# A change to a kernel

A Trainium2 kernel in Tile. Each change is traced through the code before it is run; then its result is given, and at the end why.

## The inputs

From the reference program:

~~~python
D_MODEL = 1024
BATCH = 1
SEQ = 512
DEPTH = 1
DEC_BATCH = 8
DEC_SEQ = 16
PAST_LEN = 512
CHUNK = 64
Q_BLOCK = 128
N_HEADS = D_MODEL // 128
QK_NOPE = 64
QK_ROPE = 32
V_DIM = 64
KV_LORA = D_MODEL // 4
Q_LORA = 3 * KV_LORA
CONV_CH = D_MODEL // 2
CONV_W = 31
D_FF = 4 * D_MODEL
PLE_DIM = 256
ROPE_THETA = 10000.0
RMS_EPS = 1e-6
LN_EPS = 1e-5
SM_SCALE = (QK_NOPE + QK_ROPE) ** -0.5
NEG_INF = -1e30
OFF_KV = Q_LORA
OFF_KR = OFF_KV + KV_LORA
OFF_CONV = OFF_KR + QK_ROPE
OFF_GATE = OFF_CONV + 2 * CONV_CH
IN_W = OFF_GATE + 2 * D_MODEL
kernel_name = 'mla_conformer_parallel_stream_encoder_step'
_drawn_inputs = setup_inputs
def setup_inputs(seed: int = 0) -> dict:
    key = jax.random.key(seed)
    ks = jax.random.split(key, 32)
    f32 = jnp.float32
    L = DEPTH
    def nrm(k, shape, scale):
        return jax.random.normal(k, shape, f32) * scale
    def gain(k, n):
        return 1.0 + 0.1 * jax.random.normal(k, (L, n), f32)
    return {
        'x_prompt': nrm(ks[0], (BATCH, SEQ, D_MODEL), 1.0),
        'x_sample': nrm(ks[1], (DEC_BATCH, DEC_SEQ, D_MODEL), 1.0),
        'p_prompt': nrm(ks[2], (L, BATCH, SEQ, PLE_DIM), 1.0),
        'p_sample': nrm(ks[3], (L, DEC_BATCH, DEC_SEQ, PLE_DIM), 1.0),
        'cache_kv_latent': nrm(ks[4], (L, DEC_BATCH, PAST_LEN, KV_LORA), 1.0),
        'cache_k_rope': nrm(ks[5], (L, DEC_BATCH, PAST_LEN, QK_ROPE), 1.0),
        'cache_conv': nrm(ks[6], (L, DEC_BATCH, CONV_W - 1, CONV_CH), 0.5),
        'norm_mix_g': gain(ks[7], D_MODEL),
        'w_in': nrm(ks[8], (L, D_MODEL, IN_W), D_MODEL ** -0.5),
        'q_norm_g': gain(ks[9], Q_LORA),
        'w_uq': nrm(ks[10], (L, Q_LORA, N_HEADS, QK_NOPE + QK_ROPE), Q_LORA ** -0.5),
        'kv_norm_g': gain(ks[11], KV_LORA),
        'w_uk': nrm(ks[12], (L, KV_LORA, N_HEADS, QK_NOPE), KV_LORA ** -0.5),
        'w_uv': nrm(ks[13], (L, KV_LORA, N_HEADS, V_DIM), KV_LORA ** -0.5),
        'w_attn_out': nrm(ks[14], (L, N_HEADS * V_DIM, D_MODEL), (N_HEADS * V_DIM) ** -0.5),
        'conv_w': nrm(ks[15], (L, CONV_W, CONV_CH), CONV_W ** -0.5),
        'conv_b': nrm(ks[16], (L, CONV_CH), 0.01),
        'conv_ln_g': gain(ks[17], CONV_CH),
        'conv_ln_b': nrm(ks[18], (L, CONV_CH), 0.01),
        'w_conv_out': nrm(ks[19], (L, CONV_CH, D_MODEL), CONV_CH ** -0.5),
        'w_out': nrm(ks[20], (L, D_MODEL, D_MODEL), D_MODEL ** -0.5),
        'norm_ffn_g': gain(ks[21], D_MODEL),
        'w_ff_up': nrm(ks[22], (L, D_MODEL, D_FF), D_MODEL ** -0.5),
        'w_ff_down': nrm(ks[23], (L, D_FF, D_MODEL), D_FF ** -0.5),
        'ple_norm_g': gain(ks[24], D_MODEL),
        'w_ple_gate': nrm(ks[25], (L, D_MODEL, D_MODEL), D_MODEL ** -0.5),
        'w_ple_proj': nrm(ks[26], (L, PLE_DIM, D_MODEL), PLE_DIM ** -0.5),
        'final_norm_g': 1.0 + 0.1 * jax.random.normal(ks[27], (D_MODEL,), f32),
    }
def setup_inputs(seed=0):
    import zlib
    import numpy as np
    out = dict(_drawn_inputs(seed))
    spreads = {}
    factors = {'cache_k_rope': 2.779,
     'q_norm_g': 8.0,
     'conv_b': 8.0,
     'conv_ln_b': 8.0,
     'ple_norm_g': 4.638}
    for name, (base, spread) in spreads.items():
        noise = np.random.default_rng([zlib.crc32(name.encode()), seed]).standard_normal(out[name].shape)
        drawn = base * np.exp(spread * noise) if base else spread * noise
        out[name] = __import__('jax').numpy.asarray(drawn.astype(out[name].dtype))
    for name, factor in factors.items():
        out[name] = (out[name] * factor).astype(out[name].dtype)
    return out
~~~

## The kernel

This version passes the check below. Parts that the changes do not touch are left out, as marked.

~~~python
from contextlib import ExitStack
import concourse.bass as bass
import concourse.tile as tile
from concourse import mybir
from concourse.masks import make_identity
from concourse._compat import with_exitstack
F32 = mybir.dt.float32
F32R = mybir.dt.float32r
AF = mybir.ActivationFunctionType
ALU = mybir.AluOpType
AX = mybir.AxisListType
P = 128
D = 1024
NP_ = 512
NB = 8
NQ = 16
NS = NB * NQ
T = NP_ + NS
HT = T // 2
NT = T // P
H = 8
DN = 64
DR = 32
HALF = DR // 2
C = 256
QL = 768
CC = 512
W = 31
HIST = W - 1
FF = 4096
PLE = 256
EPS = 1e-6
LN_EPS = 1e-5
SM_SCALE = 96 ** -0.5
NEG = -1e30
# ... lines 36 to 41 stand in the diff
        self.free_ = [f"{prefix}{i}" for i in range(n)]
        self.tag = {}
    def get(self, shape, name, dt=F32):
        tag = self.free_.pop(0)
        t = self.pool.tile(shape, dt, tag=tag, name=name)
        self.tag[id(t)] = (tag, t)
        return t
    def free(self, *ts):
        for t in ts:
            self.free_.append(self.tag.pop(id(t))[0])
@with_exitstack
def encoder_step_kernel(ctx: ExitStack, tc: tile.TileContext, a: dict, o: dict):
    nc = tc.nc
    cpool = ctx.enter_context(tc.tile_pool(name="cpool", bufs=1))
    qpool = ctx.enter_context(tc.tile_pool(name="qpool", bufs=1))
    wraw = ctx.enter_context(tc.tile_pool(name="wraw", bufs=3))
# ... lines 58 to 65 stand in the diff
        return tpool.tile(shape, dt, tag="t", name=name)
# ... lines 67 to 73 stand in the diff
        return ap.rearrange("p (s n) -> p s n", s=2)
    vec = cpool.tile([P, NCOLS], F32, name="vec")
    nc.scalar.dma_start(vec, a["vec"])
    ident = cpool.tile([P, P], F32, name="ident")
    make_identity(nc, ident)
    ones = cpool.tile([P, P], F32, name="ones")
    nc.gpsimd.memset(ones, 1.0)
    pw = cpool.tile([P, 2], F32, name="pw")
    nc.gpsimd.memset(pw[:, 0:1], -0.5)
    nc.gpsimd.memset(pw[:, 1:2], -1.0)
    def col(base, i):
        return vec[:, base + i : base + i + 1]
    jobs = []
# ... lines 87 to 110 left out
    ready = []
    pos = [0]
    def prep():
        if pos[0] >= len(jobs):
            return
        src, cols, nm = jobs[pos[0]]
        pos[0] += 1
        raw = wraw.tile([P, 1024], F32, tag="raw", name=f"raw_{nm}")
        nc.sync.dma_start(raw[:, :cols], src)
        hi = wspl.tile([P, 1024], F32R, tag="hi", name=f"hi_{nm}")
        nc.scalar.activation(hi[:, :cols], raw[:, :cols], AF.Identity)
# ... lines 122 to 137 stand in the diff
    def split(hi, lo, src, g=None):
        if g is None:
            nc.scalar.activation(hi, src, AF.Identity)
            nc.vector.tensor_tensor(out=lo, in0=src, in1=hi.bitcast(F32), op=ALU.subtract)
        else:
            nc.scalar.activation(hi, src, AF.Identity, scale=g)
            nc.vector.scalar_tensor_tensor(
                out=lo, in0=src, scalar=g, in1=hi.bitcast(F32), op0=ALU.mult, op1=ALU.subtract
            )
    def colsum(src, name):
        ps = mm_ps(name)
        for s in range(2):
            nc.tensor.matmul(ps[:, s, :HT], ones, src[:, s * HT : (s + 1) * HT], start=True, stop=True)
        return ps
    def tok_sum(src, name):
        ps = s_ps(name)
        for t in range(NT):
            nc.tensor.matmul(ps[:, t : t + 1], src[:, t * P : (t + 1) * P], ones[:, 0:1], start=True, stop=True)
        return ps[:, :NT]
    def small(name):
# ... lines 158 to 170 stand in the diff
            in0=ident[:, None, :].to_broadcast([P, NT, P]),
            in1=r[:, :, None].to_broadcast([P, NT, P]),
            op=ALU.mult,
        )
        ps = colsum(dg, f"psb_{name}")
        nc.scalar.activation(v2(out), halves(ps), AF.Copy)
    def sqsum(acc, src, first, name):
        if first:
            nc.scalar.activation(acc, src, AF.Square)
        else:
            sq = tmp([P, T], name)
            nc.scalar.activation(sq, src, AF.Square)
            nc.gpsimd.tensor_tensor(out=acc, in0=acc, in1=sq, op=ALU.add)
    def sqsum_ps(acc, ps, first, name):
        if first:
            nc.scalar.activation(v2(acc), halves(ps), AF.Square)
        else:
            sq = tmp([P, T], name)
            nc.scalar.activation(v2(sq), halves(ps), AF.Square)
            nc.gpsimd.tensor_tensor(out=acc, in0=acc, in1=sq, op=ALU.add)
    def big(name):
        t = [[Q.get([P, 4, T], f"{name}{p}{i}", F32R) for i in range(2)] for p in "hl"]
        return t, [(t[0][k // 4][:, k % 4, :], t[1][k // 4][:, k % 4, :]) for k in range(8)]
# ... lines 194 to 226 stand in the diff
        nc.gpsimd.tensor_tensor(out=uP[:, ct, HIST:], in0=ga[:, :NP_], in1=gb[:, :NP_], op=ALU.mult)
        nc.gpsimd.tensor_tensor(
            out=uS[:, ct, :, HIST:],
            in0=ga[:, NP_:].rearrange("p (b q) -> p b q", b=NB),
# ... lines 231 to 236 stand in the diff
        for ct in range(4):
            for j in range(W):
                wj = col(CW, ct * W + j)
                for dst, src in (
                    (acc[:, ct, :NP_], uP[:, ct, j : j + NP_]),
                    (
                        acc[:, ct, NP_:].rearrange("p (b q) -> p b q", b=NB),
                        uS[:, ct, :, j : j + NQ],
                    ),
                ):
                    if j == 0:
                        nc.vector.tensor_scalar(
                            out=dst, in0=src, scalar1=wj, scalar2=col(CB, ct), op0=ALU.mult, op1=ALU.add
                        )
                    else:
                        nc.vector.scalar_tensor_tensor(
                            out=dst, in0=src, scalar=wj, in1=dst, op0=ALU.mult, op1=ALU.add
                        )
# ... lines 255 to 301 stand in the diff
        o2 = tmp([P, T], f"o2_{name}")
        t1 = tmp([P, T], f"t1_{name}")
        t2 = tmp([P, T], f"t2_{name}")
        nc.gpsimd.tensor_tensor(out=o1[:n], in0=xa, in1=cs, op=ALU.mult)
        nc.vector.tensor_tensor(out=t1[:n], in0=xb, in1=sn, op=ALU.mult)
        nc.vector.tensor_tensor(out=o1[:n], in0=o1[:n], in1=t1[:n], op=ALU.subtract)
        nc.gpsimd.tensor_tensor(out=o2[:n], in0=xb, in1=cs, op=ALU.mult)
        nc.vector.tensor_tensor(out=t2[:n], in0=xa, in1=sn, op=ALU.mult)
        nc.vector.tensor_tensor(out=o2[:n], in0=o2[:n], in1=t2[:n], op=ALU.add)
        return o1, o2
    o1, o2 = rope_pair(kra[:HALF], krb[:HALF], HALF, "k")
# ... lines 313 to 346 stand in the diff
            nc.scalar.dma_start(
                qT[h // 4][64 + i * HALF : 64 + (i + 1) * HALF, h % 4, :], ot[h * HALF : (h + 1) * HALF]
            )
    for m in range(4):
        ps = mm_ps(f"qn{m}")
        gemm(ps, blocks(slab(), range(6)), cq)
        for j in range(2):
            h = 2 * m + j
            nc.vector.tensor_tensor(
                out=v2(qT[h // 4][:DN, h % 4, :]),
                in0=ps[j * DN : (j + 1) * DN, :, :HT],
                in1=v2(cbc[j * DN : (j + 1) * DN]),
                op=ALU.mult,
            )
        taps(4)
# ... lines 362 to 370 stand in the diff
            nc.vector.tensor_tensor(out=v2(g_), in0=halves(ps), in1=v2(r1), op=ALU.mult)
            nc.scalar.activation(ap[m], g_, AF.Sigmoid)
            taps(6)
        return t, ap
    sc_t, sc = gate("sc")
# ... lines 376 to 408 stand in the diff
        for i in range(2):
            m = 2 * j + i
            ps = mm_ps(f"co{m}")
# ... lines 412 to 419 stand in the diff
            ps = s_ps(f"qlat{ct}{g}")
            for i in range(4):
                h = 4 * g + i
                nc.tensor.matmul(
                    ps[:, i * NS : (i + 1) * NS],
                    wuk[:, h, ct * P : (ct + 1) * P],
                    qT[g][:DN, i, NP_:],
# ... lines 427 to 435 left out
    wq = Q.get([P, 2560], "wuv_qrs")
# ... lines 437 to 439 left out
    for g in range(2):
        nc.gpsimd.tensor_copy(
            qrs[64:96, :, 4 * g : 4 * g + 4, :],
            qT[g][64:96, :, NP_:].rearrange("p h (b q) -> p b h q", b=NB),
        )
    oT = []
    def softmax(p_ap, s_ap, n, name):
        nm = spool.tile([P, 1], F32, tag="nm", name=f"nm_{name}")
        nc.vector.tensor_reduce(nm, s_ap, axis=AX.X, op=ALU.max, negate=True)
        rs = spool.tile([P, 1], F32, tag="rs", name=f"rs_{name}")
        nc.scalar.activation(p_ap, s_ap, AF.Exp, bias=nm, scale=1.0, accum_out=rs)
        ri = spool.tile([P, 1], F32, tag="ri", name=f"ri_{name}")
        nc.vector.reciprocal(ri, rs)
# ... lines 453 to 468 stand in the diff
            for ct in range(2)
# ... lines 470 to 476 stand in the diff
        for i, (w_, x_, xn) in enumerate(chunks):
            nc.tensor.matmul(ps[:, 0, :], w_, x_, start=i == 0, stop=i == 2)
# ... lines 479 to 497 stand in the diff
                    po[:, ct * P : (ct + 1) * P],
                    latb[:, k, ct * P : (ct + 1) * P],
                    pT[:, k * P : (k + 1) * P],
                    start=k == 0,
                    stop=False,
                )
            nc.tensor.matmul(
# ... lines 505 to 514 stand in the diff
        for h in range(H):
            for ct in range(2):
                nc.tensor.matmul(
                    po[(h % 2) * 64 : (h % 2) * 64 + 64, (h // 2) * P : (h // 2 + 1) * P],
                    wuv[:, ct, h * 64 : (h + 1) * 64],
                    olat[:, ct, h, :],
                    start=ct == 0,
# ... lines 522 to 573 stand in the diff
        for g in range(2):
            nc.gpsimd.tensor_copy(kT[g][64:96], KR[64:96, None, :NP_].to_broadcast([32, 4, NP_]))
        ukh, ukl = slab()
        uvh, uvl = slab()
        passes = ((0, 0), (0, 1), (1, 0))
        for m in range(4):
            ps = s_ps(f"kn{m}")
            for ct in range(2):
                for n_, (i, j) in enumerate(passes):
                    w_ = (ukh, ukl)[i]
                    nc.tensor.matmul(
                        ps,
                        w_[:, (m * 2 + ct) * P : (m * 2 + ct + 1) * P],
                        latHL[:, j, ct, :],
                        start=ct == 0 and n_ == 0,
                        stop=ct == 1 and n_ == 2,
                    )
            for j in range(2):
                h = 2 * m + j
                nc.scalar.activation(kT[h // 4][:DN, h % 4, :], ps[j * DN : (j + 1) * DN, :], AF.Copy)
        vT.append(Q.get([P, 4, H * 64], "vT"))
        for t in range(4):
            ps = s_ps(f"v{t}")
            for ct in range(2):
                for n_, (i, j) in enumerate(passes):
                    w_ = (uvh, uvl)[i]
                    nc.tensor.matmul(
                        ps,
                        latHL[:, j, ct, t * P : (t + 1) * P],
                        w_[:, ct * 512 : (ct + 1) * 512],
                        start=ct == 0 and n_ == 0,
                        stop=ct == 1 and n_ == 2,
# ... lines 606 to 626 stand in the diff
        sl = slab()
        for i in range(2):
            m = 2 * j + i
            ps = mm_ps(f"ao{m}")
            gemm(ps, blocks(sl, range(4 * i, 4 * i + 4)), ot)
            nc.vector.tensor_tensor(out=v2(sa[m]), in0=halves(ps), in1=v2(sa[m]), op=ALU.mult)
            nc.vector.tensor_tensor(out=sa[m], in0=sa[m], in1=sc[m], op=ALU.add)
            split(mg[m][0], mg[m][1], sa[m])
    Q.free(*oT, *sa_t, *sc_t)
# ... lines 636 to 638 left out
    ssum = tmp([P, T], "ssum2")
    for m in range(8):
        xt = tmp([P, T], f"xr{m}")
        nc.sync.dma_start(xt, a["xT"][m * P : (m + 1) * P, :])
        ps = mm_ps(f"wo{m}")
        gemm(ps, blocks(slab(), range(8)), mg)
        nc.vector.tensor_tensor(out=v2(x2[m]), in0=halves(ps), in1=v2(xt), op=ALU.add)
        split(h2[m][0], h2[m][1], x2[m], col(G_FFN, m))
# ... lines 647 to 653 stand in the diff
    chunks = {}
    ssum = None
    for c in range(9):
        if c < 8:
            hi, lo = (Q.get([P, 4, T], f"f{s}{c}", F32R) for s in "hl")
            chunks[c] = (hi, lo)
            for j in range(4):
                ps = mm_ps(f"up{c}_{j}")
                gemm(ps, blocks(slab(), range(8)), h2)
# ... lines 663 to 669 left out
        if c > 0:
            hi, lo = chunks.pop(c - 1)
            xs = [(hi[:, k, :], lo[:, k, :]) for k in range(4)]
            if c == 8:
                h3_t, h3 = big("h3")
                ssum = tmp([P, T], "ssum3")
            for j in range(4):
                sl = slab()
                for i in range(2):
# ... lines 679 to 685 left out
                    if c == 8:
                        nc.vector.tensor_tensor(out=ac[m], in0=ac[m], in1=r2, op=ALU.mult)
                        nc.vector.tensor_tensor(out=x2[m], in0=ac[m], in1=x2[m], op=ALU.add)
                        split(h3[m][0], h3[m][1], x2[m], col(G_PLE, m))
                        sqsum(ssum, x2[m], m == 0, f"sq3{m}")
            Q.free(hi, lo)
    R.free(r2)
    Q.free(*ac_t)
    pe = Q.get([P, 2, T], "pT")
    nc.scalar.dma_start(pe, a["pT"])
    pl = Q.get([P, 4, T], "pHL", F32R)
# ... lines 697 to 715 stand in the diff
    spread(r4, rstd(ssum, D, EPS, "r4", 0), "r4")
    for m in range(8):
        nc.vector.scalar_tensor_tensor(
            out=x2[m], in0=x2[m], scalar=col(G_FIN, m), in1=r4, op0=ALU.mult, op1=ALU.mult
        )
        nc.sync.dma_start(o["y"][m * P : (m + 1) * P, :], x2[m])
_OUTS = {
    "y": (D, T),
    "lat": (C, T),
# ... lines 725 to 728 left out
def _layout(i):
# ... lines 730 to 742 left out
    lat = f["cache_kv_latent"][0]
# ... lines 744 to 790 left out
    pos = np.concatenate([np.arange(NP_), np.tile(512 + np.arange(NQ), NB)]).astype(np.float32)
    inv = np.float32(10000.0) ** (-np.arange(HALF, dtype=np.float32) / np.float32(HALF))
    ang = (pos[None, :] * inv[:, None]).astype(np.float32)
    a["rope"] = np.stack([np.tile(np.cos(ang), (H, 1)), np.tile(np.sin(ang), (H, 1))], 1).astype(np.float32)
    return a
def kernel(**inputs):
# ... lines 797 to 816 left out
    y, lat, kr = g["y"].T, g["lat"].T, g["kr"].T
# ... lines 818 to 829 left out
~~~

## The check

Each version is built for the chip and then run in the instruction-level simulator with its race detector on. The run must end, and the outputs must be finite and agree with the reference within bounds. A version can fail by a data race, a semaphore race, a deadlock, NaN or inf, wrong values, a read of memory that it has not written, or a refusal by the build. The simulator fills memory that was never written with NaN and refuses most reads of bytes that still belong to an earlier tile. Tile gives a tile its slot at its first write; tiles of one tag take their slots in the order in which the code first writes them, while other ready work may be reordered; a deadlock over slots is found when the kernel is built. The race detector takes semaphore waits and drains, with what follows from them, as order. Queue order serves between TensorE's matmuls and transposes, except in the row-tile case below; on another engine it does not order a compute instruction's write after an earlier compute instruction's read, whatever the distance. It also counts as data races, when nothing orders them, two engines on one PSUM bank and 32-partition quadrant, reads included; two matmuls from different row tiles of one tiling mode into one bank and quadrant; and two Pool instructions in which different Q7 cores both read or both write the same 16 partitions, the cores being counted from each operand's start partition. A wait on an engine's compute instruction covers its earlier compute instructions. Most reads of SBUF or PSUM bytes last written under another tensor's name are refused, padding included.

## Change 1, to the kernel above

~~~diff
--- before.py
+++ after.py
@@ -36,6 +36,8 @@
 G_MIX, G_Q, G_KV, G_FFN, G_PLE, G_FIN = 0, 8, 14, 16, 24, 32
 LN_G, LN_B, CB, CW = 40, 44, 48, 52
 NCOLS = CW + 4 * W
+FAST = 300
+SLOW = 120
 class Slots:
     def __init__(self, pool, prefix, n, cols):
         self.pool, self.prefix, self.cols = pool, prefix, cols
@@ -58,8 +60,7 @@
     wspl = ctx.enter_context(tc.tile_pool(name="wspl", bufs=3))
     tpool = ctx.enter_context(tc.tile_pool(name="tpool", bufs=9))
     spool = ctx.enter_context(tc.tile_pool(name="spool", bufs=4))
-    psm = ctx.enter_context(tc.tile_pool(name="psm", bufs=2, space=bass.MemoryType.PSUM))
-    pss = ctx.enter_context(tc.tile_pool(name="pss", bufs=4, space=bass.MemoryType.PSUM))
+    psm = ctx.enter_context(tc.tile_pool(name="psm", bufs=4, space=bass.MemoryType.PSUM))
     Q = Slots(qpool, "q", 14, 2560)
     R = Slots(cpool, "r", 2, 640)
     def tmp(shape, name, dt=F32):
@@ -67,7 +68,7 @@
     def mm_ps(name):
         return psm.tile([P, 2, 512], F32, tag="mm", name=name)
     def s_ps(name):
-        return pss.tile([P, 512], F32, tag="s", name=name)
+        return mm_ps(name)[:, 0, :]
     def halves(ps, m=P):
         return ps[:m, :, :HT]
     def v2(ap):
@@ -122,16 +123,28 @@
         lo = wspl.tile([P, 1024], F32R, tag="lo", name=f"lo_{nm}")
         nc.vector.tensor_tensor(out=lo[:, :cols], in0=raw[:, :cols], in1=hi[:, :cols].bitcast(F32), op=ALU.subtract)
         ready.append((hi, lo))
-    def slab():
-        while len(ready) < 2 and pos[0] < len(jobs):
+    def slab(ahead=2):
+        while len(ready) < ahead and pos[0] < len(jobs):
             prep()
         return ready.pop(0)
-    def gemm(ps, ws, xs, m=P):
+    later = []
+    def after(n, fn):
+        later.append([n, fn])
+    def tick():
+        for p_ in later:
+            p_[0] -= 1
+        due = [p_ for p_ in later if p_[0] <= 0]
+        later[:] = [p_ for p_ in later if p_[0] > 0]
+        for _, fn in due:
+            fn()
+    def gemm(ps, ws, xs, m=P, first=True, last=True):
         n = len(ws)
         for k, ((wh, wl), (xh, xl)) in enumerate(zip(ws, xs)):
-            for w_, x_, st, sp in ((wh, xh, k == 0, False), (wh, xl, False, False), (wl, xh, False, k == n - 1)):
+            for w_, x_, st, sp in ((wh, xh, first and k == 0, False), (wh, xl, False, False), (wl, xh, False, last and k == n - 1)):
                 for s in range(2):
                     nc.tensor.matmul(ps[:m, s, :HT], w_, x_[:, s * HT : (s + 1) * HT], start=st, stop=sp)
+        if last:
+            tick()
     def blocks(sl, idx, m=P):
         hi, lo = sl
         return [(hi[:, i * m : (i + 1) * m], lo[:, i * m : (i + 1) * m]) for i in idx]
@@ -158,13 +171,19 @@
         return spool.tile([P, NT], F32, tag="st", name=name)
     def vpow(out, in_, which):
         nc.gpsimd.tensor_tensor(out=out, in0=in_, in1=pw[:, which : which + 1].to_broadcast([P, NT]), op=ALU.pow)
-    def rstd(ssum, width, eps, name, which=0):
+    def rstd(*args, **kw):
+        with tc.high_priority(offset=FAST):
+            return rstd_(*args, **kw)
+    def rstd_(ssum, width, eps, name, which=0, out=None):
         ps = tok_sum(ssum, f"ps_{name}")
-        r = small(name)
+        r = small(name) if out is None else out
         nc.vector.tensor_scalar(out=r, in0=ps, scalar1=1.0 / width, scalar2=eps, op0=ALU.mult, op1=ALU.add)
         vpow(r, r, which)
         return r
     def spread(out, r, name):
+        with tc.high_priority(offset=FAST):
+            spread_(out, r, name)
+    def spread_(out, r, name):
         dg = tmp([P, T], f"dg_{name}")
         nc.vector.tensor_tensor(
             out=dg.rearrange("p (t n) -> p t n", t=NT),
@@ -194,33 +213,18 @@
     def drop(t):
         for p in t:
             Q.free(*p)
+    ctx.enter_context(tc.manual_schedule(engines={mybir.EngineType.PE, mybir.EngineType.SP}))
     uP = Q.get([P, 4, HIST + NP_], "uP")
     uS = Q.get([P, 4, NB, HIST + NQ], "uS")
     acc = Q.get([P, 4, T], "acc")
     hT_t, hT = big("hT")
     r1 = R.get([P, T], "r1")
+    r1c = cpool.tile([P, NT], F32, name="r1c")
+    r1sq = cpool.tile([P, NT], F32, name="r1sq")
     ssum = tmp([P, T], "ssum")
-    for k in range(8):
-        xt = tmp([P, T], f"xt{k}")
-        nc.sync.dma_start(xt, a["xT"][k * P : (k + 1) * P, :])
-        if k == 0:
-            prep()
-        split(hT[k][0], hT[k][1], xt, col(G_MIX, k))
-        sqsum(ssum, xt, k == 0, f"sqx{k}")
-    nc.gpsimd.memset(uP[:, :, 0:HIST], 0.0)
-    nc.scalar.dma_start(uS, a["conv_hist"])
-    r1c = cpool.tile([P, NT], F32, name="r1c")
-    nc.vector.tensor_copy(r1c, rstd(ssum, D, EPS, "r1"))
-    r1sq = cpool.tile([P, NT], F32, name="r1sq")
-    nc.vector.tensor_tensor(out=r1sq, in0=r1c, in1=r1c, op=ALU.mult)
-    spread(r1, r1c, "r1")
-    for ct in range(4):
-        psa = mm_ps(f"glu_a{ct}")
-        gemm(psa, blocks(slab(), range(8)), hT)
+    def glu_out(ct, psa, psb):
         ga = tmp([P, T], f"ga{ct}")
         nc.vector.tensor_tensor(out=v2(ga), in0=halves(psa), in1=v2(r1), op=ALU.mult)
-        psb = mm_ps(f"glu_b{ct}")
-        gemm(psb, blocks(slab(), range(8)), hT)
         gb = tmp([P, T], f"gb{ct}")
         nc.vector.tensor_tensor(out=v2(gb), in0=halves(psb), in1=v2(r1), op=ALU.mult)
         nc.scalar.activation(gb, gb, AF.Sigmoid)
@@ -231,6 +235,34 @@
             in1=gb[:, NP_:].rearrange("p (b q) -> p b q", b=NB),
             op=ALU.mult,
         )
+    psa, psb = mm_ps("glu_a0"), mm_ps("glu_b0")
+    ws = None
+    for k in range(8):
+        xt = tmp([P, T], f"xt{k}")
+        nc.sync.dma_start(xt, a["xT"][k * P : (k + 1) * P, :])
+        if k == 0:
+            ws = blocks(slab(1), range(8)), blocks(slab(1), range(8))
+        split(hT[k][0], hT[k][1], xt, col(G_MIX, k))
+        sqsum(ssum, xt, k == 0, f"sqx{k}")
+        for ps, w_ in zip((psa, psb), ws):
+            gemm(ps, w_[k : k + 1], hT[k : k + 1], first=k == 0, last=k == 7)
+    nc.gpsimd.memset(uP[:, :, 0:HIST], 0.0)
+    nc.sync.dma_start(uS, a["conv_hist"])
+    for ct in range(1, 4):
+        psa1 = mm_ps(f"glu_a{ct}")
+        wa = blocks(slab(), range(8))
+        if ct == 1:
+            gemm(psa1, wa[:4], hT[:4], last=False)
+            rstd(ssum, D, EPS, "r1", out=r1c)
+            nc.vector.tensor_tensor(out=r1sq, in0=r1c, in1=r1c, op=ALU.mult)
+            gemm(psa1, wa[4:], hT[4:], first=False)
+            spread(r1, r1c, "r1")
+            glu_out(0, psa, psb)
+        else:
+            gemm(psa1, wa, hT)
+        psb1 = mm_ps(f"glu_b{ct}")
+        gemm(psb1, blocks(slab(), range(8)), hT)
+        glu_out(ct, psa1, psb1)
     nc.scalar.dma_start(o["conv_p"], uP[:, :, NP_:])
     nc.scalar.dma_start(o["conv_s"], uS[:, :, :, NQ:])
     def conv_ops():
@@ -255,47 +287,63 @@
                 yield
     conv = conv_ops()
     def taps(n):
-        for _ in range(n):
-            next(conv, None)
+        with tc.high_priority(offset=-SLOW):
+            for _ in range(n):
+                next(conv, None)
     kv = Q.get([P, 4, T], "kv")
-    ssum = tmp([P, T], "ssum_kv")
+    ssum_kv = ssum = tmp([P, T], "ssum_kv")
     for m in range(2):
         ps = mm_ps(f"kv{m}")
         gemm(ps, blocks(slab(), range(8)), hT)
         nc.scalar.activation(v2(kv[:, m, :]), halves(ps), AF.Copy)
         sqsum(ssum, kv[:, m, :], m == 0, f"sqkv{m}")
         taps(4)
-    def joint_rstd(out, ssum, width, name, scale):
+    def joint_rstd(ssum, width, name, scale):
+        with tc.high_priority(offset=FAST):
+            return joint_rstd_(ssum, width, name, scale)
+    def joint_rstd_(ssum, width, name, scale):
         ps = tok_sum(ssum, f"ps_{name}")
         r = small(name)
         nc.vector.scalar_tensor_tensor(out=r, in0=ps, scalar=1.0 / width, in1=r1sq, op0=ALU.mult, op1=ALU.mult)
         nc.vector.tensor_scalar(out=r, in0=r, scalar1=EPS, scalar2=None, op0=ALU.add)
         vpow(r, r, 0)
         nc.vector.scalar_tensor_tensor(out=r, in0=r, scalar=scale, in1=r1c, op0=ALU.mult, op1=ALU.mult)
-        spread(out, r, name)
+        return r
     keep = Q.get([P, 2560], "keep")
     cos = keep[:, : 2 * T].rearrange("p (i n) -> p i n", i=2)
     latn = keep[:, 1280:1536]
     latS = keep[:, 1536:1792].rearrange("p (c n) -> p c n", c=2)
     KR = keep[:96, 1792:2432]
-    nc.scalar.dma_start(cos, a["rope"])
+    nc.sync.dma_start(cos, a["rope"])
+    latHL = Q.get([P, 2, 2, NP_], "latHL", F32R)
     ps = mm_ps("kr")
+    def kv_stat():
+        r = joint_rstd(ssum_kv, C, "rkv", 1.0)
+        after(1, lambda: kv_norm(r))
+    def kv_norm(r):
+        rkv = tmp([P, T], "rkv")
+        spread(rkv, r, "rkv")
+        for m in range(2):
+            nc.vector.scalar_tensor_tensor(
+                out=kv[:, 2 + m, :], in0=kv[:, m, :], scalar=col(G_KV, m), in1=rkv, op0=ALU.mult, op1=ALU.mult
+            )
+            nc.scalar.dma_start(o["lat"][m * P : (m + 1) * P, :], kv[:, 2 + m, :])
+        split(latHL[:, 0], latHL[:, 1], kv[:, 2:4, :NP_])
+        nc.gpsimd.tensor_copy(latS, kv[:, 2:4, NP_:])
+        after(1, lat_new)
+    def lat_new():
+        ps = s_ps("latnew")
+        for m in range(2):
+            nc.tensor.transpose(ps[:, m * P : (m + 1) * P], kv[:, 2 + m, NP_:], ident)
+        nc.scalar.activation(latn, ps[:, :C], AF.Copy)
+        Q.free(kv)
+    after(1, kv_stat)
     gemm(ps, blocks(slab(), range(8), 64), hT, 64)
-    rkv = tmp([P, T], "rkv")
-    joint_rstd(rkv, ssum, C, "rkv", 1.0)
-    for m in range(2):
-        nc.vector.scalar_tensor_tensor(
-            out=kv[:, 2 + m, :], in0=kv[:, m, :], scalar=col(G_KV, m), in1=rkv, op0=ALU.mult, op1=ALU.mult
-        )
-        nc.scalar.dma_start(o["lat"][m * P : (m + 1) * P, :], kv[:, 2 + m, :])
     taps(4)
-    latHL = Q.get([P, 2, 2, NP_], "latHL", F32R)
-    split(latHL[:, 0], latHL[:, 1], kv[:, 2:4, :NP_])
     kra = tmp([P, T], "kra")
     krb = tmp([P, T], "krb")
     nc.vector.tensor_tensor(out=v2(kra[:HALF]), in0=ps[:HALF, :, :HT], in1=v2(r1[:HALF]), op=ALU.mult)
     nc.vector.tensor_tensor(out=v2(krb[:HALF]), in0=ps[32 : 32 + HALF, :, :HT], in1=v2(r1[32 : 32 + HALF]), op=ALU.mult)
-    kro = tmp([P, T], "kro")
     def rope_pair(xa, xb, n, name):
         cs, sn = cos[:n, 0, :], cos[:n, 1, :]
         o1 = tmp([P, T], f"o1_{name}")
@@ -313,34 +361,33 @@
     for i, ot in enumerate((o1, o2)):
         nc.scalar.dma_start(o["kr"][i * HALF : (i + 1) * HALF, :], ot[:HALF])
         nc.scalar.dma_start(KR[64 + i * HALF : 64 + (i + 1) * HALF, :], ot[:HALF])
-    ps = s_ps("latnew")
-    for m in range(2):
-        nc.tensor.transpose(ps[:, m * P : (m + 1) * P], kv[:, 2 + m, NP_:], ident)
-    nc.scalar.activation(latn, ps[:, :C], AF.Copy)
-    nc.gpsimd.tensor_copy(latS, kv[:, 2:4, NP_:])
-    Q.free(kv)
     cqA = [Q.get([P, 4, T], f"cq{i}", F32R) for i in range(3)]
     cq = [(cqA[0][:, k, :], cqA[1][:, k, :]) for k in range(4)] + [
         (cqA[2][:, k, :], cqA[2][:, 2 + k, :]) for k in range(2)
     ]
     cbc = R.get([P, T], "cbc")
-    ssum = tmp([P, T], "ssum_cq")
+    ssum_cq = ssum = tmp([P, T], "ssum_cq")
     for m in range(6):
         ps = mm_ps(f"cq{m}")
         gemm(ps, blocks(slab(), range(8)), hT)
         split(v2(cq[m][0]), v2(cq[m][1]), halves(ps), col(G_Q, m))
         sqsum_ps(ssum, ps, m == 0, f"sqcq{m}")
         taps(5)
-    joint_rstd(cbc, ssum, QL, "cbc", SM_SCALE)
+    def cq_stat():
+        r = joint_rstd(ssum_cq, QL, "cbc", SM_SCALE)
+        after(1, lambda: spread(cbc, r, "cbc"))
+    after(1, cq_stat)
     qT = [Q.get([96, 4, T], f"qT{i}") for i in range(2)]
     xr = []
+    psq = [mm_ps(f"qr{m}") for m in range(2)]
     for m in range(2):
-        ps = mm_ps(f"qr{m}")
-        gemm(ps, blocks(slab(), range(6)), cq)
+        gemm(psq[m], blocks(slab(), range(6)), cq)
+        taps(4)
+    for m in range(2):
+        ps = psq[m]
         x_ = tmp([P, T], f"qr{m}")
         nc.vector.tensor_tensor(out=v2(x_), in0=halves(ps), in1=v2(cbc), op=ALU.mult)
         xr.append(x_)
-        taps(4)
     o1, o2 = rope_pair(xr[0], xr[1], P, "q")
     for i, ot in enumerate((o1, o2)):
         for h in range(H):
@@ -362,9 +409,11 @@
     Q.free(*cqA)
     R.free(cbc)
     def gate(name):
-        t = [Q.get([P, 4, T], f"{name}{i}") for i in range(2)]
-        ap = [t[m // 4][:, m % 4, :] for m in range(8)]
+        t, ap = [], []
         for m in range(8):
+            if m % 4 == 0:
+                t.append(Q.get([P, 4, T], f"{name}{m // 4}"))
+            ap.append(t[-1][:, m % 4, :])
             ps = mm_ps(f"{name}{m}")
             gemm(ps, blocks(slab(), range(8)), hT)
             g_ = tmp([P, T], f"{name}r{m}")
@@ -376,33 +425,65 @@
     taps(W * 4)
     Q.free(uP, uS)
     swT = [Q.get([P, 4, T], f"sw{i}", F32R) for i in range(2)]
-    s_ = tmp([P, T], "lnsum")
+    lnsum = tmp([P, T], "lnsum")
     s2 = tmp([P, T], "lnsum2")
-    nc.gpsimd.tensor_tensor(out=s_, in0=acc[:, 0, :], in1=acc[:, 1, :], op=ALU.add)
+    nc.gpsimd.tensor_tensor(out=lnsum, in0=acc[:, 0, :], in1=acc[:, 1, :], op=ALU.add)
     nc.vector.tensor_tensor(out=s2, in0=acc[:, 2, :], in1=acc[:, 3, :], op=ALU.add)
-    nc.vector.tensor_tensor(out=s_, in0=s_, in1=s2, op=ALU.add)
-    ps = colsum(s_, "ps_mu")
-    mu = tmp([P, T], "mu")
-    nc.scalar.activation(v2(mu), halves(ps), AF.Copy, scale=1.0 / CC)
-    ssum = tmp([P, T], "ssum_ln")
-    for ct in range(4):
-        nc.vector.tensor_tensor(out=acc[:, ct, :], in0=acc[:, ct, :], in1=mu, op=ALU.subtract)
-        sqsum(ssum, acc[:, ct, :], ct == 0, f"sqln{ct}")
-    rln = tmp([P, T], "rln")
-    spread(rln, rstd(ssum, CC, LN_EPS, "rln"), "rln")
-    for ct in range(4):
-        nc.vector.tensor_tensor(out=acc[:, ct, :], in0=acc[:, ct, :], in1=rln, op=ALU.mult)
-        sg = tmp([P, T], f"sg{ct}")
-        nc.scalar.activation(sg, acc[:, ct, :], AF.Sigmoid, bias=col(LN_B, ct), scale=col(LN_G, ct))
-        nc.gpsimd.tensor_scalar(
-            out=acc[:, ct, :], in0=acc[:, ct, :], scalar1=col(LN_G, ct), scalar2=col(LN_B, ct), op0=ALU.mult, op1=ALU.add
-        )
-        nc.gpsimd.tensor_tensor(out=sg, in0=sg, in1=acc[:, ct, :], op=ALU.mult)
-        split(swT[0][:, ct, :], swT[1][:, ct, :], sg)
-    Q.free(acc)
+    nc.vector.tensor_tensor(out=lnsum, in0=lnsum, in1=s2, op=ALU.add)
+    def ln_center():
+        ps = colsum(lnsum, "ps_mu")
+        mu = tmp([P, T], "mu")
+        nc.scalar.activation(v2(mu), halves(ps), AF.Copy, scale=1.0 / CC)
+        ssum = tmp([P, T], "ssum_ln")
+        for ct in range(4):
+            nc.vector.tensor_tensor(out=acc[:, ct, :], in0=acc[:, ct, :], in1=mu, op=ALU.subtract)
+            sqsum(ssum, acc[:, ct, :], ct == 0, f"sqln{ct}")
+        after(2, lambda: ln_stat(ssum))
+    def ln_stat(ssum):
+        r = rstd(ssum, CC, LN_EPS, "rln")
+        after(1, lambda: ln_out(r))
+    def ln_out(r):
+        rln = tmp([P, T], "rln")
+        spread(rln, r, "rln")
+        for ct in range(4):
+            nc.vector.tensor_tensor(out=acc[:, ct, :], in0=acc[:, ct, :], in1=rln, op=ALU.mult)
+            sg = tmp([P, T], f"sg{ct}")
+            nc.scalar.activation(sg, acc[:, ct, :], AF.Sigmoid, bias=col(LN_B, ct), scale=col(LN_G, ct))
+            nc.gpsimd.tensor_scalar(
+                out=acc[:, ct, :],
+                in0=acc[:, ct, :],
+                scalar1=col(LN_G, ct),
+                scalar2=col(LN_B, ct),
+                op0=ALU.mult,
+                op1=ALU.add,
+            )
+            nc.gpsimd.tensor_tensor(out=sg, in0=sg, in1=acc[:, ct, :], op=ALU.mult)
+            split(swT[0][:, ct, :], swT[1][:, ct, :], sg)
+        Q.free(acc)
+    after(1, ln_center)
     sa_t, sa = gate("sa")
     drop(hT_t)
     R.free(r1)
+    ring_latT = Q.get([P, 2560], "ring_latT")
+    ring_lat = [Q.get([P, 2560], "ring_lat0")]
+    wuk = Q.get([DN, H, C], "wukT")
+    def lat_view(b):
+        lt = ring_lat[b % 4 // 2]
+        return lt[:, b % 2 * 1024 : (b % 2 + 1) * 1024].rearrange("p (k c) -> p k c", k=4)
+    def key_view(b):
+        lt = ring_latT[:, b % 2 * 1024 : (b % 2 + 1) * 1024].rearrange("p (k c) -> p k c", k=2)
+        return lt, (ring_latT, ring_lat[0])[b % 2][64:96, 2048:2560]
+    def key_load(b):
+        lt, kr_ = key_view(b)
+        nc.sync.dma_start(lt, a["cache_latT"][b].rearrange("(k p) n -> p k n", p=P))
+        nc.sync.dma_start(kr_, a["cache_krT"][b])
+    def lat_load(b):
+        nc.sync.dma_start(lat_view(b), a["cache_lat"][b].rearrange("(k p) c -> p k c", p=P))
+    for b in range(2):
+        key_load(b)
+    nc.sync.dma_start(wuk, a["w_ukT"])
+    for b in range(2):
+        lat_load(b)
     sw = [(swT[0][:, k, :], swT[1][:, k, :]) for k in range(4)]
     for j in range(4):
         sl = slab()
@@ -412,8 +493,9 @@
             gemm(ps, blocks(sl, range(4 * i, 4 * i + 4)), sw)
             nc.vector.tensor_tensor(out=v2(sc[m]), in0=halves(ps), in1=v2(sc[m]), op=ALU.mult)
     Q.free(*swT)
-    wuk = Q.get([DN, H, C], "wukT")
-    nc.sync.dma_start(wuk, a["w_ukT"])
+    ring_lat.append(Q.get([P, 2560], "ring_lat1"))
+    for b in range(2, 4):
+        lat_load(b)
     qlat = Q.get([P, 2, NB, H, NQ], "qlat")
     for ct in range(2):
         for g in range(2):
@@ -453,16 +535,12 @@
         nc.vector.tensor_scalar(out=p_ap, in0=p_ap, scalar1=ri, scalar2=None, op0=ALU.mult)
     NK = 512 + NQ
     st = {}
+    def new_load(b):
+        ln = wq[:NQ, 2048 + b % 2 * C : 2048 + (b % 2 + 1) * C]
+        nc.sync.dma_start(ln, latn[b * NQ : (b + 1) * NQ, :])
+        st["n", b] = ln
     def samp_a(b):
-        cl = Q.get([P, 2560], f"cache{b}")
-        latb = cl[:, :1024].rearrange("p (k c) -> p k c", k=4)
-        latTb = cl[:, 1024 : 1024 + 2 * 512].rearrange("p (k c) -> p k c", k=2)
-        krb_ = cl[64:96, 2048:2560]
-        nc.sync.dma_start(latb, a["cache_lat"][b].rearrange("(k p) c -> p k c", p=P))
-        nc.sync.dma_start(latTb, a["cache_latT"][b].rearrange("(k p) n -> p k n", p=P))
-        nc.sync.dma_start(krb_, a["cache_krT"][b])
-        ln = spool.tile([NQ, C], F32, tag="ln", bufs=2, name=f"ln{b}")
-        nc.sync.dma_start(ln, latn[b * NQ : (b + 1) * NQ, :])
+        latTb, krb = key_view(b)
         ps = mm_ps(f"ss{b}")
         chunks = [
             (qlat[:, ct, b].rearrange("p h q -> p (h q)"), latTb[:, ct, :], latS[:, ct, b * NQ : (b + 1) * NQ])
@@ -470,7 +548,7 @@
         ] + [
             (
                 qrs[64:96, b].rearrange("p h q -> p (h q)"),
-                krb_,
+                krb,
                 KR[64:96, NP_ + b * NQ : NP_ + (b + 1) * NQ],
             )
         ]
@@ -479,19 +557,22 @@
             nc.tensor.matmul(ps[:, 1, :NQ], w_, xn, start=i == 0, stop=i == 2)
         pb = tmp([P, T], f"p{b}")
         softmax(pb[:, :NK], ps.rearrange("p s n -> p (s n)")[:, :NK], NK, f"s{b}")
-        st["s", b] = (cl, latb, ln, pb)
+        st["s", b] = (pb, ps)
     olat = Q.get([P, 2, H, NS], "olat")
     def samp_b(b):
-        cl, latb, ln, pb = st.pop(("s", b))
-        pt = s_ps(f"pt{b}")
-        pt2 = s_ps(f"ptn{b}")
+        pb, ps = st["s", b]
         for k in range(4):
-            nc.tensor.transpose(pt[:, k * P : (k + 1) * P], pb[:, k * P : (k + 1) * P], ident)
-        nc.tensor.transpose(pt2[:NQ, :P], pb[:, 512:NK], ident)
+            nc.tensor.transpose(ps[:, 1, k * P : (k + 1) * P], pb[:, k * P : (k + 1) * P], ident)
+        nc.tensor.transpose(ps[:NQ, 0, :P], pb[:, 512:NK], ident)
         pT = tmp([P, T], f"pT{b}")
-        nc.scalar.activation(pT[:, :512], pt, AF.Copy)
-        nc.vector.tensor_copy(pT[:NQ, 512:640], pt2[:NQ, :P])
-        po = s_ps(f"po{b}")
+        nc.scalar.activation(pT[:, :512], ps[:, 1, :], AF.Copy)
+        nc.vector.tensor_copy(pT[:NQ, 512:640], ps[:NQ, 0, :P])
+        st["s", b] = (pT, ps)
+    def samp_c(b):
+        pT, ps = st.pop(("s", b))
+        latb = lat_view(b)
+        ln = st.pop(("n", b))
+        po = ps[:, 0, 256:512]
         for ct in range(2):
             for k in range(4):
                 nc.tensor.matmul(
@@ -505,10 +586,9 @@
                 po[:, ct * P : (ct + 1) * P], ln[:, ct * P : (ct + 1) * P], pT[:NQ, 512:640], start=False, stop=True
             )
         nc.vector.tensor_copy(
-            olat[:, :, :, b * NQ : (b + 1) * NQ],
-            po[:, : 2 * P].rearrange("p (c h q) -> p c h q", c=2, h=H),
+            olat[:, :, :, b * NQ : (b + 1) * NQ], po.rearrange("p (c h q) -> p c h q", c=2, h=H)
         )
-        Q.free(cl)
+    oT = []
     def samp_out():
         oT.extend(Q.get([P, 4, T], f"oT{i}", F32R) for i in range(2))
         po = s_ps("so")
@@ -522,52 +602,6 @@
                     stop=ct == 1,
                 )
         split(oT[0][:, :, NP_:], oT[1][:, :, NP_:], po.rearrange("p (m n) -> p m n", m=4))
-    def prompt_a(h):
-        ps1, ps2 = mm_ps(f"s1_{h}"), mm_ps(f"s2_{h}")
-        p1, p2 = tmp([P, T], f"p1_{h}"), tmp([P, T], f"p2_{h}")
-        where = {3: (ps1, 0, p1, 0), 0: (ps1, 1, p1, 512), 2: (ps2, 0, p2, 0), 1: (ps2, 1, p2, 384)}
-        out = {}
-        for t in (3, 0, 2, 1):
-            ps, s, p_, off = where[t]
-            nk = (t + 1) * P
-            nc.tensor.matmul(
-                ps[:, s, :nk],
-                qT[h // 4][:, h % 4, t * P : (t + 1) * P],
-                kT[h // 4][:, h % 4, :nk],
-                start=True,
-                stop=True,
-            )
-            nc.vector.memset(ps[0:64, s, nk - 64 : nk], NEG)
-            out[t] = p_[:, off : off + nk]
-            softmax(out[t], ps[:, s, :nk], nk, f"p{h}_{t}")
-        st["p", h] = out
-    def prompt_b(h):
-        pr = st.pop(("p", h))
-        ptA, ptB, ptC = s_ps(f"ptA{h}"), s_ps(f"ptB{h}"), s_ps(f"ptC{h}")
-        where = {0: (ptA, 0), 1: (ptB, 0), 3: (ptB, 384), 2: (ptC, 0)}
-        for t in (3, 0, 2, 1):
-            for k in range(t + 1):
-                ps, off = where[k]
-                nc.tensor.transpose(
-                    ps[:, off + (t - k) * P : off + (t - k + 1) * P], pr[t][:, k * P : (k + 1) * P], ident
-                )
-        pTA, pTB, pTC = tmp([P, T], f"pTA{h}"), tmp([P, T], f"pTB{h}"), None
-        nc.scalar.activation(pTA[:, :512], ptA, AF.Copy)
-        nc.vector.tensor_copy(pTB[:, :512], ptB)
-        pTC = tmp([P, T], f"pTC{h}")
-        nc.scalar.activation(pTC[:, :256], ptC[:, :256], AF.Copy)
-        src = {0: pTA[:, :512], 1: pTB[:, :384], 2: pTC[:, :256], 3: pTB[:, 384:512]}
-        if h % 2 == 0:
-            st["o"] = s_ps(f"o{h}")
-        po = st["o"]
-        r0 = (h % 2) * 64
-        for k in range(4):
-            nc.tensor.matmul(
-                po[r0 : r0 + 64, k * P :], vT[0][:, k, h * 64 : (h + 1) * 64], src[k], start=k == 0, stop=k == 3,
-                skip_group_check=True,
-            )
-        if h % 2 == 1:
-            split(oT[0][:, h // 2, :NP_], oT[1][:, h // 2, :NP_], po)
     kT, vT = [], []
     def prompt_kv():
         kT.extend(Q.get([96, 4, NP_], f"kT{i}") for i in range(2))
@@ -606,21 +640,97 @@
                     )
             nc.vector.tensor_copy(vT[0][:, t, :], ps)
         Q.free(latHL, keep)
-    seq = [("s", b) for b in range(NB)] + [("p", h) for h in range(H)]
-    fa = {"s": samp_a, "p": prompt_a}
-    fb = {"s": samp_b, "p": prompt_b}
-    for i in range(len(seq) + 1):
-        if i < len(seq):
-            fa[seq[i][0]](seq[i][1])
-        if i > 0:
-            k_, n_ = seq[i - 1]
-            fb[k_](n_)
-            if (k_, n_) == ("s", NB - 2):
-                Q.free(qlat)
-                prompt_kv()
-            if (k_, n_) == ("s", NB - 1):
-                samp_out()
-    Q.free(*qT, *kT, *vT, wq, olat)
+    def prompt_a(h, ts):
+        ps = mm_ps(f"sp{h}_{ts[0]}")
+        p_ = tmp([P, T], f"pp{h}_{ts[0]}")
+        off, out = 0, {}
+        for t in ts:
+            nk = (t + 1) * P
+            nc.tensor.matmul(
+                ps[:, 0, off : off + nk],
+                qT[h // 4][:, h % 4, t * P : (t + 1) * P],
+                kT[h // 4][:, h % 4, :nk],
+                start=True,
+                stop=True,
+            )
+            out[t] = off
+            off += nk
+        for t in ts:
+            nk = (t + 1) * P
+            s0 = out[t]
+            nc.vector.memset(ps[0:64, 0, s0 + nk - 64 : s0 + nk], NEG)
+            softmax(p_[:, s0 : s0 + nk], ps[:, 0, s0 : s0 + nk], nk, f"p{h}_{t}")
+        st["p", h, ts] = (ps, p_, out)
+    def prompt_b(h, ts):
+        ps, p_, out = st["p", h, ts]
+        col0, n = {}, 0
+        for k in range(max(ts) + 1):
+            for t in ts:
+                if t >= k:
+                    col0.setdefault(k, n)
+                    nc.tensor.transpose(
+                        ps[:, 1, n : n + P], p_[:, out[t] + k * P : out[t] + (k + 1) * P], ident
+                    )
+                    n += P
+        pT = tmp([P, T], f"pTp{h}_{ts[0]}")
+        half = n // 2
+        nc.scalar.activation(pT[:, :half], ps[:, 1, :half], AF.Copy)
+        nc.vector.tensor_copy(pT[:, half:n], ps[:, 1, half:n])
+        st["p", h, ts] = (ps, pT, col0, n)
+    def prompt_c(h, ts):
+        ps, pT, col0, n = st.pop(("p", h, ts))
+        r0 = h % 2 * 64
+        nq = len(ts) * P
+        for k in range(max(ts) + 1):
+            q0 = max(0, k - ts[0]) * P
+            nc.tensor.matmul(
+                ps[r0 : r0 + 64, 0, q0:nq],
+                vT[0][:, k, h * 64 : (h + 1) * 64],
+                pT[:, col0[k] : col0[k] + nq - q0],
+                start=k == 0,
+                stop=k == max(ts),
+                skip_group_check=True,
+            )
+        c0 = ts[0] * P
+        split(
+            oT[0][r0 : r0 + 64, h // 2, c0 : c0 + nq],
+            oT[1][r0 : r0 + 64, h // 2, c0 : c0 + nq],
+            ps[r0 : r0 + 64, 0, :nq],
+        )
+    new_load(0)
+    samp_a(0)
+    key_load(2)
+    samp_a(1)
+    key_load(3)
+    samp_b(0)
+    for b in range(NB):
+        if b + 1 < NB:
+            new_load(b + 1)
+        if 1 < b + 2 < NB:
+            if b + 2 > 3:
+                lat_load(b + 2)
+        if b + 2 < NB:
+            samp_a(b + 2)
+            if b + 4 < NB:
+                key_load(b + 4)
+        if b == 6:
+            Q.free(qlat, ring_lat[0], ring_latT)
+            prompt_kv()
+        if b + 1 < NB:
+            samp_b(b + 1)
+        samp_c(b)
+    units = [(h, ts) for h in range(H) for ts in ((3,), (0, 1), (2,))]
+    for i in range(3):
+        prompt_a(*units[i])
+    samp_out()
+    prompt_b(*units[0])
+    for i in range(len(units)):
+        if i + 1 < len(units):
+            prompt_b(*units[i + 1])
+        if i + 3 < len(units):
+            prompt_a(*units[i + 3])
+        prompt_c(*units[i])
+    Q.free(*qT, *kT, *vT, wq, olat, ring_lat[1])
     mg_t, mg = big("mg")
     ot = [(oT[0][:, k, :], oT[1][:, k, :]) for k in range(4)]
     for j in range(4):
@@ -647,7 +757,11 @@
         sqsum(ssum, x2[m], m == 0, f"sq2{m}")
     drop(mg_t)
     r2 = R.get([P, T], "r2")
-    spread(r2, rstd(ssum, D, EPS, "r2", 1), "r2")
+    ssum2 = ssum
+    def r2_stat():
+        r = rstd(ssum2, D, EPS, "r2", 1)
+        after(1, lambda: spread(r2, r, "r2"))
+    after(1, r2_stat)
     ac_t = [Q.get([P, 4, T], f"ac{i}") for i in range(2)]
     ac = [ac_t[m // 4][:, m % 4, :] for m in range(8)]
     h3_t = h3 = None
@@ -697,19 +811,22 @@
     split(pl[:, 0:2, :], pl[:, 2:4, :], pe)
     pxs = [(pl[:, k, :], pl[:, 2 + k, :]) for k in range(2)]
     r3 = R.get([P, T], "r3")
-    spread(r3, rstd(ssum, D, EPS, "r3", 0), "r3")
+    ssum3 = ssum
+    def r3_stat():
+        r = rstd(ssum3, D, EPS, "r3")
+        after(1, lambda: spread(r3, r, "r3"))
+    after(1, r3_stat)
     ssum = tmp([P, T], "ssum4")
     for m in range(8):
-        ps = mm_ps(f"pg{m}")
-        gemm(ps, blocks(slab(), range(8)), h3)
-        g_ = tmp([P, T], f"pgr{m}")
-        nc.vector.tensor_tensor(out=v2(g_), in0=halves(ps), in1=v2(r3), op=ALU.mult)
-        nc.scalar.activation(g_, g_, AF.Sigmoid)
+        psg, psp = mm_ps(f"pg{m}"), mm_ps(f"pp{m}")
+        gemm(psg, blocks(slab(), range(8)), h3)
         if m % 4 == 0:
             pp = slab()
-        ps = mm_ps(f"pp{m}")
-        gemm(ps, blocks(pp, range(2 * (m % 4), 2 * (m % 4) + 2)), pxs)
-        nc.vector.tensor_tensor(out=v2(g_), in0=halves(ps), in1=v2(g_), op=ALU.mult)
+        gemm(psp, blocks(pp, range(2 * (m % 4), 2 * (m % 4) + 2)), pxs)
+        g_ = tmp([P, T], f"pgr{m}")
+        nc.vector.tensor_tensor(out=v2(g_), in0=halves(psg), in1=v2(r3), op=ALU.mult)
+        nc.scalar.activation(g_, g_, AF.Sigmoid)
+        nc.vector.tensor_tensor(out=v2(g_), in0=halves(psp), in1=v2(g_), op=ALU.mult)
         nc.vector.tensor_tensor(out=x2[m], in0=x2[m], in1=g_, op=ALU.add)
         sqsum(ssum, x2[m], m == 0, f"sq4{m}")
     r4 = R.get([P, T], "r4")
~~~

### Trace

1. Hunks in order.
- FAST and SLOW constants are added.
- PSUM pools merge into `psm`, bufs=4, tag "mm"; `s_ps` returns half of such a tile.
- `slab(ahead)`, `after`/`tick`, and `first`/`last` flags in `gemm`.
- `rstd`, `spread`, `joint_rstd` get priority wrappers; `rstd` gains `out`.
- `manual_schedule` for PE and SP; the first GLU pair is interleaved with the input load.
- Taps get low priority; kv, cq, layer norm, r2 and r3 statistics are deferred.
- `gate` takes Q slots lazily.
- Cache rings `ring_latT`, `ring_lat`; `ln` moves into `wq`.
- Sampled and prompt attention become a/b/c stages in one PSUM tile each.
- In the last block the gate's multiply and sigmoid move behind the projection gemm.

2. PSUM space. One tile [P,2,512] fp32 is 4 KiB, two banks; four make 16 KiB, exactly the eight banks per partition in the Trainium skill's page on PSUM. It fits.

3. First GLU pair. `slab(1)` twice pops jobs 0 and 1, the former a0, b0 order. For k=0, `first` gives start=True in both banks; for k=3 neither flag; for k=7 the third pass carries stop. `psa` and `psb` lie in different banks. At ct=1, psa, psb, psa1 and ps_r1 make four tiles; psb_r1 needs ps_r1 back, and the `tensor_scalar` before the spread releases it. `psa1` stays open across these, but in its own banks. `r1c` is written through `out=r` and `r1` by the spread before `glu_out(0, psa, psb)`. No cycle here.

4. Weight slots, bufs=3. Jobs 0 and 1 are in hand; at ct=1 job 2 takes the third slot and job 3 waits for job 0, whose gemms precede it on PE. At the end pp, the current gate slab and the next make three. Every SP load waits only for work written earlier, so program order on SP can proceed.

5. Does any deferred value get read before it is written in code order? `tick` empties due entries before calling them, so `after` calls made within wait for a later gemm. kr gemm: `kv_stat`. cq0: `kv_norm`. cq1: `lat_new`, which frees kv. qr0: `cq_stat`; qr1: `spread(cbc...)`, then the loop reading `cbc`. sa0: `ln_center`, sa2: `ln_stat`, sa3: `ln_out`; swT is first read after the gate. pg0: `r3_stat`; pp0: r3 spread, then `in1=v2(r3)`. up0_0 and up0_1 produce r2; its printed read is at c==8. Lambdas bind local `r`, and `ssum_kv`, `ssum_cq`, `ssum2`, `ssum3` are never rebound. Order holds.

6. Q slots, 14. uP, uS, acc, hT(4), kv, keep, latHL = 10; cqA 13; kv freed 12; qT 14. After cqA: 11; sc 13; uP/uS freed 11; swT 13; sa0 14; acc freed at sa3, 13; sa1 14 at m=4. hT dropped 10; latT, lat0, wuk 13; swT freed 11; lat1 12; qlat 13. The free of wuk is in lines left out, but the old kernel's count at `prompt_kv` (8 held plus wq, olat, one cache, three new = 14) requires it. Then wq and olat reach 14. At b==6 three go, three come, then latHL and keep go: 12; oT 14. `free_.pop(0)` never meets an empty list.

7. Is a ring overwritten before its reader? `key_load(2)` follows `samp_a(0)`; in the loop `key_load(b + 4)` follows `samp_a(b + 2)`, same parity. `lat_load(4)` at b=2 replaces batch 0, read by `samp_c(0)` at b=0; `lat_load(7)` at b=5 replaces batch 3, read at b=3. At b==6 ring_lat[0] is freed; batches 6 and 7 use index 1. `new_load(7)` reads latn before `prompt_kv` frees keep. Each region is written under the name it is read by. Rope keys sit on partitions 64 to 96 as before.

8. `ln` uses wq columns 2048 to 2560. The definitions of wuv and qrs are not shown; their sizes are 2*512 and 8*128 columns, 2048 together. `new_load(b+1)` reuses the half read by `samp_c(b-1)`, one trip earlier. No overlap follows from the sizes.

9. Sampled PSUM reuse. `samp_b` overwrites bank 1 and [0:16, 0:128] of bank 0 after softmax has read the scores. `po` uses columns 256 to 512 of bank 0; its start=True clears bits, not data, and the transposed columns are copied out before, since `pT` feeds the last matmul and same-bank pairs are serialized. The row-64 key matmul and the row-0 `ln` matmul share the bank, but softmax and the copies stand between. Live tiles peak at three; with two at b=6 `prompt_kv` has two left.

10. Prompt units. (3,): 512 score columns; (0,1): 128+256; (2,): 384. For (0,1) the transposes give col0 {0:0, 1:256}, n=384; k=0 writes 0:256 from pT 0:256, k=1 writes 128:256 from 256:384, accumulating onto set bits. For (3,), q0=0 and col0=k*128. For (2,), three blocks, nq=128. r0=64 output stays on the partitions of the split. All correct widths.

11. Do ACT `ps[:, 1, :half]` and DVE `ps[:, 1, half:n]` collide? They read one bank, disjoint columns, which the skill's PSUM page calls a collision. They are one tile, however, and Tile makes any two engines on one bank of one tensor take turns. `split` with `sqsum_ps` on a cq tile had the same pair in kind. Closed.

12. Depth at the prompt: units 0, 1, 2 and "so" fill four slots; `prompt_a(3)` takes so's after its split; later each `prompt_a(i+3)` takes unit i-1's, finished by `prompt_c`. Tag "t", nine slots: rope q peaks at six, prompt below that. The st tiles and spool tags stay within four.

13. Weighing: no step ended in a fault. The riskiest new access is the shared bank-1 evacuation in `prompt_b`, closed by serialization within the one tile `ps`; next, the fixed PE and SP order, closed by the slot counts. A remaining doubt is the scheduling calls themselves, whose behaviour is not shown. A pass is expected.

Verdict before the run: it passes the check (chance of passing: 82 in 100).

### Result

The version passed the check.

## Why change 1 passed

A near version deadlocked:

~~~text
DeadlockException: Deadlock detected!
Tile hi_w_glu_6_470 (needed by I-471, InstActivation from kernel.py::120) is waiting for a slot of tag 'hi' of pool 'wspl' (bufs=3); all of that tag's slots are held by hi_w_glu_3_276, hi_w_glu_4_340, hi_w_glu_5_415.
Tile psb_r1_370 (needed by I-371, InstMatmult from kernel.py::161) is waiting for a slot of tag 'mm' of pool 'psm' (bufs=4); all of that tag's slots are held by glu_a0_101, glu_a1_267, glu_b0_102, glu_b1_337.
Tile raw_w_kv_1_651 (needed by I-652, InstDMACopy from kernel.py::118) is waiting for a slot of tag 'raw' of pool 'wraw' (bufs=3); all of that tag's slots are held by raw_w_glu_6_468, raw_w_glu_7_530, raw_w_kv_0_585.
[cut]
~~~

From that version to this one (the hunks that bear on the fault; 12 others are left out):

~~~diff
--- before.py
+++ after.py
@@ -241,21 +249,19 @@
     nc.gpsimd.memset(uP[:, :, 0:HIST], 0.0)
     nc.sync.dma_start(uS, a["conv_hist"])
-    for ct in range(4):
-        if ct > 0:
-            psa1 = mm_ps(f"glu_a{ct}")
-            gemm(psa1, blocks(slab(), range(8)), hT)
-            if ct == 1:
-                rstd(ssum, D, EPS, "r1", out=r1c)
-                nc.vector.tensor_tensor(out=r1sq, in0=r1c, in1=r1c, op=ALU.mult)
-                psb1 = mm_ps(f"glu_b{ct}")
-                wb = blocks(slab(), range(8))
-                gemm(psb1, wb[:4], hT[:4], last=False)
-                spread(r1, r1c, "r1")
-                gemm(psb1, wb[4:], hT[4:], first=False)
-                glu_out(0, psa, psb)
-            else:
-                psb1 = mm_ps(f"glu_b{ct}")
-                gemm(psb1, blocks(slab(), range(8)), hT)
-            glu_out(ct, psa1, psb1)
+    for ct in range(1, 4):
+        psa1 = mm_ps(f"glu_a{ct}")
+        wa = blocks(slab(), range(8))
+        if ct == 1:
+            gemm(psa1, wa[:4], hT[:4], last=False)
+            rstd(ssum, D, EPS, "r1", out=r1c)
+            nc.vector.tensor_tensor(out=r1sq, in0=r1c, in1=r1c, op=ALU.mult)
+            gemm(psa1, wa[4:], hT[4:], first=False)
+            spread(r1, r1c, "r1")
+            glu_out(0, psa, psb)
+        else:
+            gemm(psa1, wa, hT)
+        psb1 = mm_ps(f"glu_b{ct}")
+        gemm(psb1, blocks(slab(), range(8)), hT)
+        glu_out(ct, psa1, psb1)
     nc.scalar.dma_start(o["conv_p"], uP[:, :, NP_:])
     nc.scalar.dma_start(o["conv_s"], uS[:, :, :, NQ:])
~~~

The tightest place is the `mm` tag at ct=1: four slots, with the statistics' PSUM tiles now drawn from the same tag as the gemm outputs.

In the near version `psb1` received `gemm(psb1, wb[:4], hT[:4], last=False)` before `spread(r1, r1c, "r1")`. The message lists the holders at that point: glu_a0, glu_b0, glu_a1, glu_b1. `psb_r1` waited for one of them. Yet glu_a0 and glu_b0 are released by `glu_out(0, psa, psb)`, glu_a1 by `glu_out(ct, psa1, psb1)`, and both multiply by `r1`, which the spread produces from `psb_r1`. glu_b1 still needed its second half-gemm, written after the spread. The cycle closes. The waits on `hi` and `raw` are likely consequences: hi_w_glu_3 is held for that same half-gemm.

In the passing version only glu_a0, glu_b0 and glu_a1 hold slots at the spread, and both half-gemms of `psa1` are written before it. `ps_r1` takes the fourth slot, `tensor_scalar` reads it out, and `psb_r1` takes the slot again. `glu_out(0, psa, psb)` follows, and `psb1` gets its first write only afterwards.

The deciding rule, from the check's text: a tile takes its slot at its first write, and tiles of one tag are first written in code order. The count of four is in the code and the message.

On a chip. No chip run of this version is shown, and a pass in the simulator leaves that open.

The trace in hindsight. The forecast was right. Step 3 decided it: "psa, psb, psa1 and ps_r1 make four tiles; psb_r1 needs ps_r1 back", released by `tensor_scalar`. That is the point where the near version locked. One sentence of step 3 is loose: `psa1` stays open across `ps_r1`, but its second half-gemm is written before the spread, so its group is complete before `psb_r1`; the slot count is unaffected. Recounts agree: the Q slots peak at 14, the sampled tiles at three, the prompt units plus "so" at four. Step 13 named the `prompt_b` evacuation as the riskiest access and put the slot counts second; the near run shows that the slot count at ct=1 was the narrow place. Step 6 inferred the free of wuk, and step 8 the wuv and qrs sizes, from lines left out. The result settles the doubt about the scheduling calls for this build and simulator run only.

To carry over. When separate PSUM pools are merged under one tag and a statistic is moved in between gemms, count the tiles still held at the first write of each of the statistic's tiles, and if they hold all of that tag's slots, check that at least one can be released without its result.
